# Transformer layer: two Strassen FFNs, gated attention-convolution mixer, cross-attention, final norm

A Trainium2 kernel in Tile, and a series of changes to it. Each change is traced through the code, then its result is given.

The kernel runs one layer on 512 tokens of width 1024: an FFN, a mixer that gates attention heads and a short convolution, cross-attention to a memory of 256 tokens, a second FFN and a final norm. Matrix products run on TensorE from hi and lo float32r parts, three matmuls per product; ScalarE makes the hi part, VectorE the lo part, and the FFNs use a seven-product Strassen scheme driven by `Plan`. The mixer and cross-attention are a list of steps that `run` traces while it loads weight blocks into `x1` tiles and splits them ahead of use. SBUF tiles come from tags with a fixed number of slots, such as eight for `A`, four for `x1` and 43 for `a` in the mixer phase, and all matmul outputs share eight `ps` banks. The framework derives waits from tile accesses, and a slot passes on when the last access of its tile is done.

## The inputs

The reference program's inputs, by name, type and shape:

~~~text
x: float32 [1, 512, 1024]
mem: float32 [1, 256, 1024]
g_ffn1: float32 [1024]
w_ffn1_gu: float32 [1024, 5632]
w_ffn1_down: float32 [2816, 1024]
g_mix: float32 [1024]
w_in: float32 [1024, 8192]
b_gate: float32 [2048]
conv_w: float32 [3, 1024]
w_conv_out: float32 [1024, 1024]
w_attn_out: float32 [1024, 1024]
w_o: float32 [1024, 1024]
g_cross: float32 [1024]
g_mem: float32 [1024]
w_cq: float32 [1024, 1024]
w_ckv: float32 [1024, 2048]
w_co: float32 [1024, 1024]
g_ffn2: float32 [1024]
w_ffn2_gu: float32 [1024, 5632]
w_ffn2_down: float32 [2816, 1024]
g_final: float32 [1024]
~~~

## The kernel

This version passes the check below. Parts that the changes do not touch are left out, as marked.

~~~python
from contextlib import ExitStack, contextmanager
import concourse.bass as bass
import concourse.tile as tile
from concourse import mybir
from concourse._compat import with_exitstack
from concourse.masks import make_identity
F32 = mybir.dt.float32
F32R = mybir.dt.float32r
I32 = mybir.dt.int32
AF = mybir.ActivationFunctionType
ALU = mybir.AluOpType
AX = mybir.AxisListType
P = 128
S = 512
D = 1024
KC = D // P
M = 256
FF = 2816
FC = FF // P
HEADS = 8
XH = 4
EPS = 1e-6
G_FFN1, G_MIX, G_CROSS, G_MEM, G_FFN2 = (8 * i for i in range(5))
B_GC, B_GS = 40, 48
CW = 56
NCONST = 80
BLOCKS = tuple((n, min(512, FF - n)) for n in range(0, FF, 512))
def _pairs():
    out = []
    for n, w in BLOCKS:
        c, m = n // P, w // P // 2
        out += [(c + j, c + m + j) for j in range(m)]
    return out
PAIRS = _pairs()
UP = (1, 2, 5, 3, 6, 7, 4)
DOWN = (1, 5, 6, 3, 7, 2, 4)
BANK = {1: "A", 2: "B", 3: "C", 4: "A", 5: "C", 6: "A", 7: "A"}
OPENS = (1, 2, 5)
SIDE = (1, 2, 4, 7, 6, 5, 3)
WIDE = 1408
AHEAD = 2
UNITS_AHEAD, LOADS_AHEAD = 4, 5
@with_exitstack
def layer_kernel(ctx, tc, xt, xr, memt, consts, g_final, w_gu1, w_dn1, w_dt1, w_qk, w_v, w_cx, w_cb, w_gate,
                 w_mix, w_o, w_ck, w_cv, w_cq, w_co, w_gu2, w_dn2, w_dt2, out):
    nc = tc.nc
    cpool = ctx.enter_context(tc.tile_pool(name="cpool", bufs=1))
    spool = ctx.enter_context(tc.tile_pool(name="spool", bufs=4))
    psum = ctx.enter_context(tc.tile_pool(name="psum", bufs=8, space=bass.MemoryType.PSUM))
    dram = ctx.enter_context(tc.tile_pool(name="dram", bufs=1, space=bass.MemoryType.DRAM))
    kept = ctx.enter_context(tc.tile_pool(name="kept", bufs=1))
    KEPT = dict(x1=((P, 1024), 4), whi=((P, 1024), 3), wlo=((P, 1024), 3), E=((P, 4, S), 2), A=((P, S), 8),
                first=((P, 1024), 2))
    pools = {}
    def kept_tile(tag, dt=F32):
        shape, n = KEPT[tag]
        return kept.tile(list(shape), dt, tag=tag, name=nm(tag), bufs=n)
    @contextmanager
    def phase(**bufs):
        with ExitStack() as s:
            for name, n in bufs.items():
                pools[name] = s.enter_context(tc.tile_pool(name=nm(name), bufs=n, reuse_waits="tile"))
            yield
    names = {}
    def nm(base):
        names[base] = names.get(base, 0) + 1
        return f"{base}{names[base]}"
    def act_tile(dt=F32):
        return pools["a"].tile([P, S], dt, tag="a", name=nm("a"))
    def front():
        out = [(kept_tile("A", F32R), kept_tile("A", F32R)) for _ in range(4)]
        for _ in range(2):
            t = kept_tile("E", F32R)
            out += [(t[:, 0, :], t[:, 1, :]), (t[:, 2, :], t[:, 3, :])]
        return out
    def wide_tile(dt=F32):
        return pools["a"].tile([P, WIDE], dt, tag="Z", name=nm("w"), bufs=3)
    def bank(shape=(P, S)):
        return psum.tile(list(shape), F32, tag="ps", name=nm("ps"))
    def zbank():
        return psum.tile([P, S], F32, tag="ps", name=nm("z"))
    cst = cpool.tile([P, NCONST], F32, name="cst")
    def col(base, i):
        return cst[:, base + i:base + i + 1]
    ident = cpool.tile([P, P], F32, name="ident")
    ones = cpool.tile([P, P], F32, name="ones")
    nc.gpsimd.memset(ones, 1.0)
    scratch = spool.tile([P, 1], F32, tag="scratch", name="scratch", bufs=1)
    nc.scalar.activation(scratch, ones[:, :1], AF.Copy)
    warm = zbank()
    for _ in range(8):
        nc.tensor.matmul(warm[:, :P], ones, ones, start=True, stop=True)
    make_identity(nc, ident)
    def mul(out_, a, b):
        nc.vector.tensor_tensor(out=out_, in0=a, in1=b, op=ALU.mult)
    def split_hi(hi, src, scale=None):
        if scale is None:
            nc.scalar.activation(hi, src, AF.Copy)
        else:
            nc.scalar.activation(hi, src, AF.Copy, scale=scale)
    def split_lo(lo, src, hi, scale=None):
        if scale is None:
            nc.vector.tensor_tensor(out=lo, in0=src, in1=hi.bitcast(F32), op=ALU.subtract)
        else:
            nc.vector.scalar_tensor_tensor(out=lo, in0=src, scalar=scale, in1=hi.bitcast(F32),
                                           op0=ALU.mult, op1=ALU.subtract)
    def split(src, scale=None, room=None):
        hi, lo = room or (act_tile(F32R), act_tile(F32R))
        split_hi(hi, src, scale)
        split_lo(lo, src, hi, scale)
        return hi, lo
    def split_narrow(src, scale=None):
        t = act_tile(F32R)
        hi, lo = t[:, :M], t[:, M:]
        split_hi(hi, src, scale)
        split_lo(lo, src, hi, scale)
        return hi, lo
    def split_some(src, c):
        hi = act_tile(F32R)
        lo = act_tile(F32R)
        split_hi(hi[:, c], src[:, c])
        split_lo(lo[:, c], src[:, c], hi[:, c])
        return hi, lo
    def mm3(ps, wh, wl, xh, xl, first, last, **kw):
        nc.tensor.matmul(ps, wh, xh, start=first, stop=False, **kw)
        nc.tensor.matmul(ps, wh, xl, start=False, stop=False, **kw)
        nc.tensor.matmul(ps, wl, xh, start=False, stop=last, **kw)
    prog = []
    def step(fn, block=None, half=0, width=P):
        prog.append((fn, block, half, width))
    def run():
        order = [n for n, s in enumerate(prog) if s[1] is not None]
        blocks = []
        for n in order:
            if not any(b is prog[n][1] for b in blocks):
                blocks.append(prog[n][1])
        raws, parts = [], {}
        def load():
            block = blocks[len(raws)]
            raws.append([])
            for half in range(2):
                raw = kept_tile("x1")
                nc.sync.dma_start(out=raw, in_=block[:, half * 1024:(half + 1) * 1024])
                raws[-1].append(raw)
        def prepare(n):
            _, block, half, width = prog[n]
            at = next(i for i, b in enumerate(blocks) if b is block)
            while len(raws) < min(at + 2, len(blocks)):
                load()
            hi, lo = kept_tile("whi", F32R), kept_tile("wlo", F32R)
            src = raws[at][half]
            split_hi(hi, src)
            split_lo(lo, src, hi)
            parts[n] = tuple(t.rearrange("p (k c) -> p k c", c=width) for t in (hi, lo))
        ready = used = 0
        for n, (fn, block, _, _) in enumerate(prog):
            want = 0 if n == 0 else used + 1 if block is None else used + 1 + AHEAD
            while ready < min(want, len(order)):
                prepare(order[ready])
                ready += 1
            if block is None:
                fn()
            else:
                fn(*parts.pop(n))
                used += 1
        prog.clear()
    held = []
    def evacuate(fn):
        if held:
            held.append(fn)
        else:
            fn()
    def hold():
        held.append(None)
    def release():
        fns = held[1:]
        held.clear()
        for fn in fns:
            fn()
    def tile_step(block, half, xs, evac, n=S, k0=0, ktot=KC, box=None):
        box = {} if box is None else box
        def fn(hi, lo):
            nk = hi.shape[1]
            if k0 == 0:
                box["ps"] = bank((P, n))
            ps = box["ps"]
            for k in range(nk):
                mm3(ps, hi[:, k, :], lo[:, k, :], *xs[k0 + k], k0 + k == 0, k0 + k == ktot - 1)
            if k0 + nk == ktot:
                evacuate(lambda: evac(ps))
        step(fn, block, half)
    def rows_steps(blocks, xs, ntok, evac):
        ps = {}
# ... lines 194 to 208 left out
    class Norm:
        def __init__(self, n=S, room=act_tile):
            self.n, self.acc, self.room = n, None, room
        def square(self, h):
            sq = self.room()[:, :self.n]
            nc.scalar.activation(sq, h, AF.Square)
            return sq
        def add(self, h):
            sq = self.square(h)
            if self.acc is None:
                self.acc = sq
            else:
                nc.vector.tensor_tensor(out=self.acc, in0=self.acc, in1=sq, op=ALU.add)
        def reduce(self, last=None):
            nt = self.n // P
            ps = zbank()
            parts = [self.acc] if last is None else [self.acc, last]
            for part in parts:
                for t in range(nt):
                    nc.tensor.matmul(ps[:, t:t + 1], part[:, t * P:(t + 1) * P], ones[:, 0:1],
                                     start=part is self.acc and t == 0, stop=part is parts[-1],
                                     skip_group_check=True)
            self.newton(ps[:, :nt])
        def newton(self, sums):
            nt = self.n // P
            v = spool.tile([P, nt], F32, tag="nv", name=nm("nv"))
            nc.vector.tensor_scalar(out=v, in0=sums, scalar1=1.0 / D, scalar2=EPS, op0=ALU.mult, op1=ALU.add)
            yi = spool.tile([P, nt], I32, tag="nyi", name=nm("nyi"))
            nc.vector.tensor_scalar(out=yi, in0=v.bitcast(I32), scalar1=1, scalar2=None,
                                    op0=ALU.logical_shift_right)
            y0 = spool.tile([P, nt], I32, tag="ny0", name=nm("ny0"))
            nc.vector.tensor_scalar(out=y0, in0=yi, scalar1=-1.0, scalar2=float(0x5F3759DF),
                                    op0=ALU.mult, op1=ALU.add)
            y = y0.bitcast(F32)
            for _ in range(3):
                a = spool.tile([P, nt], F32, tag="na", name=nm("na"))
                nc.vector.scalar_tensor_tensor(out=a, in0=y, scalar=-0.5, in1=y, op0=ALU.mult, op1=ALU.mult)
                b = spool.tile([P, nt], F32, tag="nb", name=nm("nb"))
                nc.vector.tensor_tensor(out=b, in0=a, in1=v, op=ALU.mult)
                y2 = spool.tile([P, nt], F32, tag="ny", name=nm("ny"), bufs=8)
                nc.vector.scalar_tensor_tensor(out=y2, in0=b, scalar=1.5, in1=y, op0=ALU.add, op1=ALU.mult)
                y = y2
            self.cols = y
        def diagonal(self):
            self.dg = act_tile(F32R), act_tile(F32R)
            for t in range(self.n // P):
                hi, lo = (d[:, t * P:(t + 1) * P] for d in self.dg)
                y = self.cols[:, t:t + 1]
                nc.vector.tensor_scalar(out=hi, in0=ident, scalar1=y, scalar2=None, op0=ALU.mult)
                nc.vector.scalar_tensor_tensor(out=lo, in0=ident, scalar=y, in1=hi.bitcast(F32),
                                               op0=ALU.mult, op1=ALU.subtract)
        def spread(self, copy=None):
            ps = zbank()[:, :self.n]
            for i, d in enumerate(self.dg):
                nc.tensor.matmul(ps, ones_r, d[:, :self.n], start=i == 0, stop=i == 1)
            self.row = act_tile()[:, :self.n]
            if copy is None:
                nc.vector.tensor_copy(out=self.row, in_=ps)
            else:
                copy(self.row, ps)
        def spread_and_release(self):
            self.diagonal()
            self.spread()
            release()
    class Unit:
        def __init__(self, fn, need=-1):
            self.fn, self.need, self.parts = fn, need, None
    class Plan:
        def __init__(self):
            self.steps, self.units, self.loads, self.loaded = [], [], [], 0
        def step(self, fn):
            self.steps.append((fn, None))
        def load(self, fn):
            self.loads.append(fn)
            return len(self.loads) - 1
        def unit(self, fn, need):
            self.units.append(Unit(fn, need))
            return self.units[-1]
        def start_loads(self, upto):
            while self.loaded < min(upto, len(self.loads)):
                self.loads[self.loaded]()
                self.loaded += 1
        def run(self):
            made = 0
            place = {id(u): n for n, u in enumerate(self.units)}
            for fn, last in self.steps:
                if last is not None:
                    while made < min(place[id(last)] + 1 + UNITS_AHEAD, len(self.units)):
                        x = self.units[made]
                        self.start_loads(x.need + 1 + LOADS_AHEAD)
                        x.parts = x.fn()
                        made += 1
                fn()
    class Weights:
        STARTS = {"x1": 0, "x2": 3, "x3": 2}
        def __init__(self, plan, tiles, n, chain, tags):
            self.plan, self.src, self.n, self.t, self.at, self.chain, self.tags = plan, tiles, n, {}, {}, chain, tags
            self.size = [q[0].shape[-1] for q in tiles]
        def load(self, x, u):
            def fn():
                t = weight_tile(self.tags[x] + ("b" if u >= 4 and x != "x2" else ""))[:, :self.size[u]]
                nc.sync.dma_start(out=t, in_=self.src[u][self.STARTS[x]])
                self.t[x, u] = t
            self.at[x, u] = self.plan.load(fn)
        EARLY = {1: ("x1", 1), 2: ("x2", None), 5: ("x1", "x3", "x1"), 3: ("x3", 1), 6: ("x1", "x1", "x2"),
                 7: ("x3", None), 4: ("x2", None)}
        LATE = {**EARLY, 2: ("x2", "x2", "x1"), 6: ("x1", None), 4: ("x1", None)}
        DMA_ONLY = {**EARLY, 5: ("x1", 2), 6: ("x1", 3), 4: ("x1", None)}
        def unit(self, i, u):
            tiles = [x for x in self.chain[i] if isinstance(x, str)]
            return self.plan.unit(lambda: self.make(i, u), max(self.at[x, u] for x in tiles))
        def make(self, i, u):
# ... lines 321 to 332 left out
            return [(hi[:, j:j + self.n], lo[:, j:j + self.n]) for j in range(0, m, self.n)]
    def mm_strassen(ps, sides, units, first, last, **kw):
        parts = [x for u in units for x in u.parts]
        for k, ((ah, al), (bh, bl)) in enumerate(zip(sides, parts)):
            nc.tensor.matmul(ps, ah, bh, start=first and k == 0, stop=False, **kw)
            nc.tensor.matmul(ps, ah, bl, start=False, stop=False, **kw)
            nc.tensor.matmul(ps, al, bh, start=False, stop=last and k == len(parts) - 1, **kw)
    xbufs = dict(x1b=2, x2=3, x3=4, x3b=2, whib=2, wlob=2)
    parity = {"n": 0}
    def weight_tile(tag, dt=F32):
        if tag in KEPT:
            return kept_tile(tag, dt)
        return pools["w"].tile([P, 1024], dt, tag=tag, name=nm(tag), bufs=xbufs[tag])
    def side_tile(dt=F32R):
        return pools["s"].tile([P, 1024], dt, tag="side", name=nm("s"))
    def up(g, r, w_gu, begin, source, norm):
        plan, parts = Plan(), {}
        spilled = dram.tile([P, 7, len(PAIRS), 256], F32, name=nm("spilled"))
        negr = spool.tile([P, 4], F32, tag="negr", name=nm("negr"))
        def half(t):
            return t.rearrange("p (k c) -> p k c", c=256)
        box = {}
        def operands():
            x = box["x"] = [kept_tile("E") for _ in range(2)]
            box["a11"], box["a21"], box["a12"], box["a22"] = (x[k][:, :, s:s + 256] for k in range(2) for s in (0, 256))
            return x
        def scale(ks):
            for k in ks:
                x = box["x"][k // 4][:, k % 4, :]
                nc.scalar.activation(x, source[k] if source else x, AF.Copy, scale=col(g, k))
# ... lines 363 to 375 left out
            def sum_(out, a, b, op):
                nc.gpsimd.tensor_tensor(out=out, in0=a, in1=b, op=op)
# ... lines 378 to 392 left out
            def copy(key, ps, scale, func=AF.Copy):
                a[key] = kept_tile("A")[:, :n]
                nc.scalar.activation(a[key], ps, func, scale=scale)
            def fused(out, ps, scale):
                nc.vector.scalar_tensor_tensor(out=out, in0=ps, scalar=scale, in1=out, op0=ALU.mult, op1=ALU.add)
# ... lines 398 to 432 left out
        for b, (_, n) in enumerate(BLOCKS):
            per = 1024 // n
            units = 4 // per
            w = Weights(plan, [[w_gu[row + q * units + u] for q in range(4)] for u in range(units)], n,
                        Weights.EARLY if b else Weights.DMA_ONLY,
                        dict(x1="x2" if b == 1 else "x1", x2="x2" if b > 1 else "x1", x3="x3"))
            row += 4 * units
            for x in w.STARTS:
                for u in range(units):
                    w.load(x, u)
            a, evac = evac_of(n)
            turns = dict(zip((1, 2), late)) if late is not None else {}
            if b == 0:
                plan.step(lambda: begin(plan, operands()))
            banks = {}
            def product(i, us, t, banks, n, evac):
                opens, name = i in OPENS, (BANK[i], t)
                if opens:
                    banks[name] = bank((P, n))
                ps = banks[name]
                sides = [tuple(x[:, k * 256 + t * P:k * 256 + (t + 1) * P] for x in parts[i]) for k in range(4)]
                mm_strassen(ps, sides, us, opens, True, skip_group_check=not opens)
                evac(i, t, ps)
            for p, i in enumerate(UP):
# ... lines 457 to 471 left out
    def down(spilled, res, w_dn, w_dt, before, done, between={}):
        plan, n = Plan(), len(PAIRS)
        tiles = [[w_dn[q * (n // 2) + u] for q in range(4)] for u in range(n // 2)] + [[w_dt[q] for q in range(4)]]
        w = Weights(plan, tiles, 512, Weights.LATE, dict(x1="x3", x2="x2", x3="x1"))
        banks = {}
        def side(i, a, m):
            box = {}
            def load():
                box["raw"] = side_tile(F32)[:, :m * 256]
                nc.sync.dma_start(out=box["raw"], in_=spilled[:, SIDE.index(i), a:a + m, :].rearrange("p n c -> p (n c)"))
            def make():
                sign = -1.0 if i == 6 else None
                hi, lo = (side_tile(F32R)[:, :m * 256] for _ in range(2))
                split_hi(hi, box["raw"], sign)
                split_lo(lo, box["raw"], hi, sign)
                return hi, lo
            return plan.unit(make, plan.load(load))
        def evac(i, t, ps):
            t2 = t + 2
            tok, half, f = {1: (t, 0, 0.5), 2: (t, 0, 0.5), 5: (t2, 1, -0.5), 3: (t, 1, -0.5), 6: (t, 1, -0.5),
                            7: (t2, 1, -0.5), 4: (t2, 0, 0.5)}[i]
            o = res(tok, half)
            nc.vector.scalar_tensor_tensor(out=o, in0=ps.rearrange("p (m c) -> p m c", c=P), scalar=f, in1=o,
                                           op0=ALU.mult, op1=ALU.add)
            done(i, t)
        def product(i, sd, us, a, m, t):
            opens, name = i in OPENS, (BANK[i], t)
            if opens and a == 0:
                banks[name] = bank()
            ps = banks[name]
            sides = [tuple(x[:, k * 256 + t * P:k * 256 + (t + 1) * P] for x in sd.parts) for k in range(m)]
            mm_strassen(ps, sides, us, opens and a == 0, a + m == n, skip_group_check=not opens)
            if a + m == n:
                evac(i, t, ps)
        cuts = list(range(0, n, 4))
        order = [(i, a) for i in DOWN[:2] for a in cuts[:-1]] + [(i, cuts[-1]) for i in DOWN[:2]]
        order += [(i, a) for i in DOWN[2:] for a in cuts]
        for place, (i, a) in enumerate(order):
            if place == 0:
                plan.step(before)
            m = min(a + 4, n) - a
            sd = side(i, a, m)
            us = []
            for u in range(a // 2, (a + m + 1) // 2):
                for x, first in (("x1", 1), ("x3", 5), ("x2", 2)):
                    if i == first:
                        w.load(x, u)
                us.append(w.unit(i, u))
            for t in range(2):
                plan.steps.append((lambda i=i, sd=sd, us=us, a=a, m=m, t=t: product(i, sd, us, a, m, t), us[-1]))
            if (i, a) in between:
                plan.step(between[i, a])
        plan.run()
    h_all = cpool.tile([P, KC, S // P, P], F32, name="h")
    h = [h_all[:, k].rearrange("p t c -> p (t c)") for k in range(KC)]
    def residual(tok, half):
        return h_all[:, 4 * half:4 * half + 4, tok, :]
    r1, rm = Norm(), Norm()
    xm, room = [None] * KC, []
    def load_x(plan, x):
        order = []
        def start(fn):
            if order:
                with tc.issue_after(order[-1].ins):
                    order.append(fn())
            else:
                order.append(fn())
        def quarter(k, s_):
            start(lambda: nc.sync.dma_start(out=x[k][:, :, s_:s_ + 256],
                                            in_=xt[4 * k:4 * k + 4, :, s_:s_ + 256].rearrange("k p s -> p k s")))
        nc.gpsimd.dma_start(out=cst, in_=consts)
        quarter(0, 0)
        plan.start_loads(2)
        quarter(1, 0)
        plan.start_loads(4)
        quarter(0, 256)
        quarter(1, 256)
        plan.start_loads(6)
        nc.sync.dma_start(out=h_all, in_=xr)
    def squares_of(tok, half, sums):
        sq = side_tile(F32)[:, :S]
        nc.scalar.activation(sq.rearrange("p (k c) -> p k c", c=P), residual(tok, half), AF.Square,
                             accum_out=sums[:, 4 * half + tok:4 * half + tok + 1])
    def add_halves(sums, n=4):
        both = spool.tile([P, n], F32, tag="both", name=nm("both"))
        nc.vector.tensor_tensor(out=both, in0=sums[:, :n], in1=sums[:, 4:4 + n], op=ALU.add)
        return both
    def norm1():
        sums = spool.tile([P, 8], F32, tag="sums1", name="sums0", bufs=2)
        for tok in range(4):
            for half in range(2):
                squares_of(tok, half, sums)
        r1.newton(add_halves(sums))
    turned = {}
    def turn_tokens(ms, ts):
        for m in ms:
            if m not in turned:
                turned[m] = bank()
        for t in ts:
            for m in ms:
                nc.tensor.transpose(out=turned[m][:, t * P:(t + 1) * P], in_=h_all[:, m, t, :], identity=ident)
    def split_turned(ms):
        for m in ms:
            ps = turned.pop(m)
            xm[m] = split(ps, col(G_MIX, m), room[(m + 4) % KC])
            nc.scalar.activation(h[m], ps, AF.Copy)
    with phase(s=12, w=1):
        spilled = up(G_FFN1, r1, w_gu1, load_x, None, norm1)
        sums = spool.tile([P, 8], F32, tag="sums1", name="sums1", bufs=2)
        def squares(i, t):
            part = {2: (t, 0), 3: (t, 1), 7: (t + 2, 1), 4: (t + 2, 0)}.get(i)
            if part is not None:
                squares_of(*part, sums)
        def upper():
            room.extend(front())
            for m in range(4, KC):
                turn_tokens([m], range(4))
                split_turned([m])
        down(spilled, residual, w_dn1, w_dt1, lambda: None, squares,
             {(2, 8): upper, (4, 4): lambda: turn_tokens(range(4), (0, 1))})
        rm.newton(add_halves(sums))
    mixer_pools = phase(a=43, c=1)
    mixer_pools.__enter__()
    fence = pools["c"].tile([P, S], F32, name="fence")
    ceil = pools["c"].tile([P, S], F32, name="ceil")
    ones_r = pools["c"].tile([P, P], F32R, name="ones_r")
    negones = pools["c"].tile([P, P], F32R, name="negones")
    negtri = pools["c"].tile([P, P], F32R, name="negtri")
    nc.vector.tensor_scalar(out=ones_r, in0=ones, scalar1=1.0, scalar2=None, op0=ALU.mult)
    def late_constants():
        nc.gpsimd.memset(fence, 1.0)
        nc.gpsimd.affine_select(out=fence[:, :P], in_=fence[:, :P], pattern=[[1, P]], compare_op=ALU.is_gt,
                                fill=0.0, base=0, channel_multiplier=-1)
        nc.gpsimd.affine_select(out=fence[:, 2 * P:], in_=fence[:, 2 * P:], pattern=[[1, 2 * P]],
                                compare_op=ALU.is_gt, fill=0.0, base=-P, channel_multiplier=-1)
        tri = act_tile()[:, :P]
        nc.gpsimd.affine_select(out=tri, in_=ones, pattern=[[-1, P]], compare_op=ALU.is_ge, fill=0.0,
                                base=0, channel_multiplier=1)
        nc.vector.tensor_scalar(out=negones, in0=ones, scalar1=-1.0, scalar2=None, op0=ALU.mult)
        nc.vector.tensor_scalar(out=negtri, in0=tri, scalar1=-1.0, scalar2=None, op0=ALU.mult)
        nc.vector.tensor_scalar(out=ceil, in0=fence, scalar1=1.0e4, scalar2=-1.0e4, op0=ALU.mult, op1=ALU.add)
    row2 = act_tile()
    qk = {}
    def ev_q(hd, ps):
        f = act_tile()
        nc.vector.scalar_tensor_tensor(out=f, in0=ps, scalar=float(P) ** -0.5, in1=rm.row,
                                       op0=ALU.mult, op1=ALU.mult)
        qk["q", hd] = split(f)
    def ev_k(hd, ps):
        f = act_tile()
        mul(f, ps, rm.row)
        qk["k", hd] = split(f)
    qk_blocks = [w_qk[hd] for hd in range(HEADS)]
    def q_step(hd):
        tile_step(qk_blocks[hd], 0, xm, lambda ps: ev_q(hd, ps))
    def k_step(hd):
        tile_step(qk_blocks[hd], 1, xm, lambda ps: ev_k(hd, ps))
    vs = {}
    def values(half):
        def ev(t, ps):
            vs[half, t] = split(ps, rm.cols[:, t:t + 1])
        rows_steps(w_v[half], xm, 4, ev)
    places = {0: (0, slice(0, S), slice(0, S)), 1: (1, slice(P, S), slice(P, S)),
# ... lines 635 to 640 left out
    def scores(hd):
# ... lines 642 to 653 left out
        for b in (2, 1, 0):
            tb = t[:, regions[b]]
            nc.vector.scalar_tensor_tensor(out=tb, in0=z[b][:, spans[b]], scalar=0.0, in1=tb,
                                           op0=ALU.max, op1=ALU.add)
            f = fenced[b]
            mul(tb[:, :f], tb[:, :f], fence[:, :f])
# ... lines 660 to 662 left out
        later = act_tile()
        nc.vector.tensor_tensor(out=later[:, 256:], in0=t[:, 896:1152], in1=t[:, 1152:], op=ALU.add)
        after1 = split_some(later, slice(256, S))
        nc.vector.tensor_tensor(out=later[:, 256:], in0=later[:, 256:], in1=t[:, 640:896], op=ALU.add)
        nc.vector.tensor_copy(out=later[:, P:256], in_=t[:, S:640])
        after0 = split_some(later, slice(P, S))
        sps[hd] = t, (hi, lo), (after0, after1)
    av = {}
    def sticks(hd):
        z = zs.pop(hd)
        t, sp, after = sps.pop(hd)
        for b in (2, 1, 0):
            if b == 2:
                sums = [(slice(256, S), negtri, sp, slice(1152, WIDE)), (slice(0, 256), negones, sp, slice(1152, WIDE)),
                        (slice(0, 256), negtri, sp, slice(896, 1152))]
            else:
                c = slice((b + 1) * P, S)
                sums = [(c, negones, after[b], c), (spans[b], negtri, sp, regions[b])]
            for co, lhs, src, ci in sums:
                for part in range(2):
                    nc.tensor.matmul(z[b][:, co], lhs, src[part][:, ci], start=False,
                                     stop=part == 1 and lhs is negtri, skip_group_check=True)
            f = slice(spans[b].start, spans[b].start + fenced[b])
# ... lines 686 to 691 left out
    def gather(hd, late):
# ... lines 693 to 700 left out
        if late:
            f = act_tile()
            nc.scalar.activation(f, y, AF.Copy)
            ys.append(f)
        else:
            ys.append(split(y))
    cv = {}
    def ev_cc(ps):
        cv["t"] = act_tile()
        mul(cv["t"], ps, row2)
    def ev_cx(c, ps):
        p = cv["t"]
        mul(p, ps, p)
        s = act_tile()
        nc.vector.tensor_scalar(out=s, in0=p, scalar1=col(CW, 16 + c), scalar2=None, op0=ALU.mult)
        nc.vector.scalar_tensor_tensor(out=s[:, 1:], in0=p[:, :S - 1], scalar=col(CW, 8 + c), in1=s[:, 1:],
                                       op0=ALU.mult, op1=ALU.add)
        nc.vector.scalar_tensor_tensor(out=s[:, 2:], in0=p[:, :S - 2], scalar=col(CW, c), in1=s[:, 2:],
                                       op0=ALU.mult, op1=ALU.add)
        mul(s, s, rm.row)
        cv["s"] = s
    def ev_cb(late, ps):
        s = cv["s"]
        mul(s, ps, s)
        yc.append(s if late else split(s))
    gates = {}
    def ev_gate(m, j, ps, sig=True):
        t = act_tile()
        mul(t, ps, rm.row)
        gates[m, j] = t
        if sig:
            sigmoid(m, j)
    def sigmoid(m, j):
        nc.scalar.activation(gates[m, j], gates[m, j], AF.Sigmoid, bias=col((B_GC, B_GS)[j], m))
    gate_blocks = [w_gate[m] for m in range(KC)]
    def gate_step(m, j, sig=True):
        tile_step(gate_blocks[m], j, xm, lambda ps: ev_gate(m, j, ps, sig))
    LATE = 5
    step(hold)
    first = {}
    def first_part(j, ks, hi=None, lo=None):
        if hi is not None:
            first[j] = bank(), hi, lo
        ps, hi, lo = first[j]
        for k in ks:
            mm3(ps, hi[:, k, :], lo[:, k, :], *xm[k], k == 4, k == 3)
        if ks[0] == 0:
            evacuate(lambda: (ev_q, ev_k)[j](0, ps))
    step(lambda: turn_tokens(range(4), (2,)))
    step(lambda hi, lo: first_part(0, range(4, KC), hi, lo), qk_blocks[0], 0)
    def lower():
        turn_tokens(range(4), (3,))
        split_turned(range(4))
# ... lines 754 to 756 left out
    step(lambda: first_part(1, range(4)))
    step(rm.spread_and_release)
    step(late_constants)
    step(lambda: mul(row2, rm.row, rm.row))
    values(0)
    cb_blocks = [w_cb[i] for i in range(KC // 2)]
    for hd in range(HEADS):
        late = hd < LATE
        step(lambda hd=hd: scores(hd))
        if hd < HEADS - 1:
            q_step(hd + 1)
            k_step(hd + 1)
        else:
            gate_step(0, 0, False)
            gate_step(0, 1, False)
        cx = w_cx[hd]
        tile_step(cx, 0, xm, ev_cc)
        step(lambda hd=hd: sticks(hd))
        tile_step(cx, 1, xm, lambda ps, hd=hd: ev_cx(hd, ps))
        tile_step(cb_blocks[hd // 2], hd % 2, xm, lambda ps, late=late: ev_cb(late, ps))
        step(lambda hd=hd, late=late: gather(hd, late))
        if hd == 3:
            values(1)
    step(lambda: (sigmoid(0, 0), sigmoid(0, 1)))
    def split_late(i):
        for lst in (ys, yc):
            t = kept_tile("first", F32R) if i == 0 else None
            lst[i] = split(lst[i], room=None if t is None else (t[:, :S], t[:, S:]))
    for m in range(1, KC):
        gate_step(m, 0)
        gate_step(m, 1)
        if m - 1 < LATE:
            step(lambda i=m - 1: split_late(i))
    mg = []
    def ev_conv_out(m, ps):
        mul(gates[m, 0], gates[m, 0], ps)
    def ev_attn_out(m, ps):
        g, f = gates.pop((m, 1)), gates.pop((m, 0))
        mul(g, g, ps)
        nc.vector.tensor_tensor(out=f, in0=f, in1=g, op=ALU.add)
        mg.append(split(f))
    for m in range(KC):
        block = w_mix[m]
        tile_step(block, 0, yc, lambda ps, m=m: ev_conv_out(m, ps))
        tile_step(block, 1, ys, lambda ps, m=m: ev_attn_out(m, ps))
    xc, rc = [], Norm()
    def after_mixer(m, ps):
        nc.vector.tensor_tensor(out=h[m], in0=ps, in1=h[m], op=ALU.add)
        if not xc:
            room[:] = front()
        xc.append(split(h[m], col(G_CROSS, m), room[m]))
        rc.add(h[m])
    mx, rmem = [], Norm(M)
    def load_mem():
        for half in range(2):
            t = kept_tile("x1").rearrange("p (k c) -> p k c", c=M)
            nc.sync.dma_start(out=t, in_=memt[:, half * 1024:(half + 1) * 1024].rearrange("p (k c) -> p k c", c=M))
            mx.append(t)
    def split_mem():
        raw = list(mx)
        mx.clear()
        for k in range(KC):
            t = raw[k // 4][:, k % 4, :]
            mx.append(split_narrow(t, col(G_MEM, k)))
            rmem.add(t)
    for i in range(KC // 2):
        block = w_o[i]
        for j in range(2):
            tile_step(block, j, mg, lambda ps, m=2 * i + j: after_mixer(m, ps))
            if i == 0 and j == 0:
                step(load_mem)
# ... lines 828 to 834 left out
    def scales():
        rc.reduce()
        for name, f in (("pos", float(M) ** -0.5), ("neg", -float(M) ** -0.5)):
            scl[name] = spool.tile([P, 4], F32, tag=name, name=name, bufs=1)
            nc.vector.tensor_scalar(out=scl[name], in0=rc.cols, scalar1=f, scalar2=None, op0=ALU.mult)
    def ev_ck(ps):
        f = act_tile()[:, :M]
        mul(f, ps, rmem.row)
        kts.append(split_narrow(f))
    for u in range(XH):
        block = w_ck[u]
        for j in range(2):
            tile_step(block, j, mx, ev_ck, n=M)
            if u == 0 and j == 0:
                step(rmem.spread_and_release)
# ... lines 850 to 852 left out
    def ev_cq(c, ps):
        cq[c] = split(ps)
    cq_blocks = [w_cq[u] for u in range(XH)]
    def cq_steps(hd):
        for j in range(2):
            tile_step(cq_blocks[hd], j, xc, lambda ps, c=2 * hd + j: ev_cq(c, ps))
    def softmax(hd):
        for two in range(2):
# ... lines 861 to 867 left out
            mxt = spool.tile([P, 2], F32, tag="mxt", name=nm("mxt"))
            nc.vector.reduce_max(out=mxt, in_=sc.rearrange("p (i m) -> p i m", m=M), axis=AX.X)
            nb = spool.tile([P, 2], F32, tag="nb1", name=nm("nb1"))
            mul(nb, mxt, scl["neg"][:, 2 * two:2 * two + 2])
            e = act_tile()
            sm = spool.tile([P, 2], F32, tag="sm", name=nm("sm"))
            for i in range(2):
                nc.scalar.activation(e[:, i * M:(i + 1) * M], sc[:, i * M:(i + 1) * M], AF.Exp, bias=nb[:, i:i + 1],
                                     scale=scl["pos"][:, 2 * two + i:2 * two + i + 1], accum_out=sm[:, i:i + 1])
            rec = spool.tile([P, 2], F32, tag="rec", name=nm("rec"))
            nc.vector.reciprocal(out=rec, in_=sm)
# ... lines 879 to 882 left out
    def turn(hd):
        pt = [bank(), bank()]
        for t in range(4):
            for mc in range(2):
                nc.tensor.transpose(out=pt[mc][:, t * P:(t + 1) * P], in_=es[hd, t][:, mc * P:(mc + 1) * P],
                                    identity=ident)
        pts[hd] = [split(ps) for ps in pt]
    def mix(hd):
        for c in range(2):
            po = bank()
            dcol = hd * 2 + c
            vc = slice((dcol % 4) * P, (dcol % 4 + 1) * P)
            for mc in range(2):
                vh, vl = vm[dcol // 4, mc]
                mm3(po, vh[:, vc], vl[:, vc], *pts[hd][mc], mc == 0, mc == 1)
            os_[dcol] = split(po)
    def cross_values(half):
        def ev(t, ps):
            vm[half, t] = split(ps, rmem.cols[:, t:t + 1])
        rows_steps(w_cv[half], mx, 2, ev)
    cq_steps(0)
# ... lines 904 to 919 left out
    step(lambda: mix(3))
    rf = Norm(room=lambda: kept_tile("A"))
    def after_cross(m, ps):
        nc.vector.tensor_tensor(out=h[m], in0=ps, in1=h[m], op=ALU.add)
        rf.add(h[m])
    for i in range(KC // 2):
        block = w_co[i]
        for j in range(2):
            tile_step(block, j, os_, lambda ps, m=2 * i + j: after_cross(m, ps))
    run()
    mixer_pools.__exit__(None, None, None)
    with phase(s=12, w=1):
        spilled = up(G_FFN2, rf, w_gu2, lambda plan, x: None, h, rf.reduce)
        gain = kept_tile("E").rearrange("p k c -> p (k c)")[:, :D]
        nc.sync.dma_start(out=gain, in_=g_final.partition_broadcast(P))
        sums2 = spool.tile([P, 8], F32, name="sums2", bufs=1)
        def turn_back():
            for m in range(KC):
                ps = bank()
                for t in range(4):
                    nc.tensor.transpose(out=ps[:, t * P:(t + 1) * P], in_=h[m][:, t * P:(t + 1) * P],
                                        identity=ident)
                nc.scalar.activation(h[m], ps, AF.Copy)
        def squares2(i, t):
            part = {2: (t, 0), 3: (t, 1), 7: (t + 2, 1), 4: (t + 2, 0)}.get(i)
            if part is not None:
                squares_of(*part, sums2)
            if i in (2, 4):
                finish(part[0])
        def finish(tok):
            ro = Norm(P)
            both = spool.tile([P, 1], F32, tag="both", name=nm("both"))
            nc.vector.tensor_tensor(out=both, in0=sums2[:, tok:tok + 1], in1=sums2[:, 4 + tok:5 + tok], op=ALU.add)
            ro.newton(both)
            for half in (1, 0):
                c = slice(half * 512, (half + 1) * 512)
                o, gh = residual(tok, half), gain[:, c].rearrange("p (k c) -> p k c", c=P)
                if half:
                    mul(o, o, gh)
                    nc.scalar.activation(o, o, AF.Copy, scale=ro.cols)
                else:
                    nc.vector.scalar_tensor_tensor(out=o, in0=o, scalar=ro.cols, in1=gh, op0=ALU.mult,
                                                   op1=ALU.mult)
                nc.sync.dma_start(out=out[tok][:, c].rearrange("p (k c) -> p k c", c=P), in_=o)
        down(spilled, residual, w_dn2, w_dt2, turn_back, squares2)
def _tiles(w):
    import numpy as np
    k, n = w.shape
    return np.ascontiguousarray(
        w.reshape(k // P, P, n // 256, 2, P).transpose(2, 1, 3, 0, 4).reshape(n // 256, P, -1))
def _paired(a, b):
    import numpy as np
    k, n = a.shape
    both = np.stack([w.reshape(k // P, P, n // P, P).transpose(2, 1, 0, 3) for w in (a, b)], axis=2)
    return np.ascontiguousarray(both.reshape(n // P, P, -1))
def _quads(w, k1, k2, n1, n2, two):
    import numpy as np
    out = []
    for ks, (n, m) in ((k1, n1), (k1, n2), (k2, n2), (k2, n1)):
        q = np.stack([w[c * P:(c + 1) * P, n:n + m] for c in ks])
        out.append(q.reshape(len(ks) // two, two, P, m).transpose(0, 2, 1, 3).reshape(-1, P, two * m))
    return np.concatenate(out)
def _up(w):
    import numpy as np
    k1, k2 = range(KC // 2), range(KC // 2, KC)
    return np.concatenate([_quads(w, k1, k2, (n, m), (FF + n, m), 1024 // m) for n, m in BLOCKS])
def _down(w):
    k1, k2 = ([p[i] for p in PAIRS] for i in range(2))
    even = len(PAIRS) // 2 * 2
    return (_quads(w, k1[:even], k2[:even], (0, 512), (512, 512), 2),
            _quads(w, k1[even:], k2[even:], (0, 512), (512, 512), 1))
def _halves(w):
    import numpy as np
    n = w.shape[1] // 512
    return np.ascontiguousarray(w.reshape(2, 4, P, n, 512).transpose(3, 0, 2, 1, 4).reshape(n, 2, P, 2048))
def kernel(**inputs):
# ... lines 996 to 1000 left out
    def chan(a):
        return a.reshape(-1, P).T
# ... lines 1003 to 1033 left out
    for name, a in arrays.items():
        a = np.ascontiguousarray(a)
        feed[f"in_{name}"] = a
        args.append(nc.dram_tensor(f"in_{name}", a.shape, mybir.dt.from_np(a.dtype), kind="ExternalInput").ap())
    args.append(nc.dram_tensor("out_t", (S // P, P, D), F32, kind="ExternalOutput").ap())
    with tile.TileContext(nc) as tc:
        layer_kernel(tc, *args)
    r = run_bass_kernel_spmd(nc, [feed], core_ids=[0])
    return np.ascontiguousarray(r.results[0]["out_t"]).reshape(1, S, D)
~~~

## The check

Each version is built for the chip and then run in the instruction-level simulator with its race detector on. The run must end, and the outputs must be finite and agree with the reference within bounds. A version can fail by a data race (a PSUM bank conflict among them), a semaphore race, a deadlock, NaN or inf, wrong values, a read of memory that it has not written, or a refusal by the build. The simulator fills memory that was never written with NaN and refuses most reads of bytes that still belong to an earlier tile. Tile gives a tile its slot at its first write; tiles of one tag take their slots in the order in which the code first writes them, while other ready work may be reordered; a deadlock over slots is found when the kernel is built.

## Change 1, to the kernel above

~~~diff
--- before.py
+++ after.py
@@ -526,6 +526,8 @@
     h = [h_all[:, k].rearrange("p t c -> p (t c)") for k in range(KC)]
     def residual(tok, half):
         return h_all[:, 4 * half:4 * half + 4, tok, :]
+    def token(tok):
+        return h_all[:, :, tok, :]
     r1, rm = Norm(), Norm()
     xm, room = [None] * KC, []
     def load_x(plan, x):
@@ -941,11 +943,14 @@
                                         identity=ident)
                 nc.scalar.activation(h[m], ps, AF.Copy)
         def squares2(i, t):
-            part = {2: (t, 0), 3: (t, 1), 7: (t + 2, 1), 4: (t + 2, 0)}.get(i)
-            if part is not None:
-                squares_of(*part, sums2)
+            tok, half = {2: (t, 0), 3: (t, 1), 7: (t + 2, 1), 4: (t + 2, 0)}.get(i, (None, None))
+            if tok is None:
+                return
+            sq = kept_tile("A")
+            nc.scalar.activation(sq.rearrange("p (k c) -> p k c", c=P), residual(tok, half), AF.Square,
+                                 accum_out=sums2[:, 4 * half + tok:4 * half + tok + 1])
             if i in (2, 4):
-                finish(part[0])
+                finish(tok)
         def finish(tok):
             ro = Norm(P)
             both = spool.tile([P, 1], F32, tag="both", name=nm("both"))
~~~

The change adds an unused view `token` and has `squares2` write its squares into a `kept_tile("A")` instead of calling `squares_of`, which uses a `side_tile`. Two things are to be checked: whether earlier holders of the eight `A` slots, from `rf` and `up`, have their last readers before `squares2` needs them, and whether both `sums2` columns of a token are written before `finish` reads them.

`rf` takes eight `A` tiles in `after_cross`. Seven end as `in1` of the add, and `rf.acc` is last read by the matmuls of `rf.reduce`, handed to `up`. The tiles of `copy` sit in `a`, a local of `up`; `down` receives only `spilled`. This `down` has no `between`, so no `front()` runs and its only `A` tiles are the eight of `squares2`. `up` is traced before `squares2` and `finish` run and needs no result of theirs, so every earlier holder drains without them. Each new `sq` has one access, its writer, and frees its slot when that ends. Its 512 columns match the 4 by 128 of `residual(tok, half)`.

The column is `4 * half + tok`. `DOWN` visits 3, 7, 2, 4: product 3 writes columns 4 and 5, 7 writes 6 and 7, 2 writes 0 and 1, 4 writes 2 and 3. `finish(tok)` follows only 2 and 4, and reads `tok` and `4 + tok`. Both writes precede that read in the code, and the accesses to `sums2` order the add behind them. `token` issues nothing.

Verdict: it passes the check.

Result: the version passed the check.

## Change 2, on top of change 1

~~~diff
--- before.py
+++ after.py
@@ -550,20 +550,14 @@
         quarter(1, 256)
         plan.start_loads(6)
         nc.sync.dma_start(out=h_all, in_=xr)
-    def squares_of(tok, half, sums):
-        sq = side_tile(F32)[:, :S]
-        nc.scalar.activation(sq.rearrange("p (k c) -> p k c", c=P), residual(tok, half), AF.Square,
-                             accum_out=sums[:, 4 * half + tok:4 * half + tok + 1])
-    def add_halves(sums, n=4):
-        both = spool.tile([P, n], F32, tag="both", name=nm("both"))
-        nc.vector.tensor_tensor(out=both, in0=sums[:, :n], in1=sums[:, 4:4 + n], op=ALU.add)
-        return both
+    def squares_of(tok, sums):
+        sq = side_tile(F32)
+        nc.scalar.activation(sq.rearrange("p (k c) -> p k c", c=P), token(tok), AF.Square, accum_out=sums[:, tok:tok + 1])
     def norm1():
-        sums = spool.tile([P, 8], F32, tag="sums1", name="sums0", bufs=2)
+        sums = spool.tile([P, 4], F32, tag="sums1", name="sums0", bufs=2)
         for tok in range(4):
-            for half in range(2):
-                squares_of(tok, half, sums)
-        r1.newton(add_halves(sums))
+            squares_of(tok, sums)
+        r1.newton(sums)
     turned = {}
     def turn_tokens(ms, ts):
         for m in ms:
@@ -579,11 +573,11 @@
             nc.scalar.activation(h[m], ps, AF.Copy)
     with phase(s=12, w=1):
         spilled = up(G_FFN1, r1, w_gu1, load_x, None, norm1)
-        sums = spool.tile([P, 8], F32, tag="sums1", name="sums1", bufs=2)
+        sums = spool.tile([P, 4], F32, tag="sums1", name="sums1", bufs=2)
         def squares(i, t):
-            part = {2: (t, 0), 3: (t, 1), 7: (t + 2, 1), 4: (t + 2, 0)}.get(i)
-            if part is not None:
-                squares_of(*part, sums)
+            tok = {2: t, 4: t + 2}.get(i)
+            if tok is not None:
+                squares_of(tok, sums)
         def upper():
             room.extend(front())
             for m in range(4, KC):
@@ -591,7 +585,7 @@
                 split_turned([m])
         down(spilled, residual, w_dn1, w_dt1, lambda: None, squares,
              {(2, 8): upper, (4, 4): lambda: turn_tokens(range(4), (0, 1))})
-        rm.newton(add_halves(sums))
+        rm.newton(sums)
     mixer_pools = phase(a=43, c=1)
     mixer_pools.__enter__()
     fence = pools["c"].tile([P, S], F32, name="fence")
@@ -782,8 +776,7 @@
     step(lambda: (sigmoid(0, 0), sigmoid(0, 1)))
     def split_late(i):
         for lst in (ys, yc):
-            t = kept_tile("first", F32R) if i == 0 else None
-            lst[i] = split(lst[i], room=None if t is None else (t[:, :S], t[:, S:]))
+            lst[i] = split(lst[i])
     for m in range(1, KC):
         gate_step(m, 0)
         gate_step(m, 1)
~~~

The change makes `squares_of` square a whole token into one column of `sums`, drops `add_halves`, and has `split_late` always take its tiles from `act_tile`. Two things are to be checked: whether all eight chunks of `token(tok)` hold finished token-major values whenever `squares` reads them, before and after `upper`, and whether tag `a` has enough slots for every split in `split_late` beside the live `gates`.

`token(tok)` spans chunks 0 to 7 of `h_all`. `norm1` reads them as loaded from `xr`. At product 2, tokens 0 and 1 have both halves finished, half 1 by product 3, and `upper` comes after. Product 4 follows `upper`, where `nc.scalar.activation(h[m], ps, AF.Copy)` for m = 4 to 7 has overwritten chunks 4 to 7 with their transposes. Tokens 2 and 3 thus sum channel-major values there: a fault of wrong values, visible only when the kernel runs.

The build meets the other place first. `LATE = 5` leaves indices 0 to 4 of `ys` and `yc` as single tiles until `split_late`. At `split_late(4)` tag `a` holds 12 `gates` (m = 0 to 5), `rm.row`, 14 pairs (indices 0 to 3 and 5 to 7, two lists) and two unsplit tiles: 12 + 1 + 28 + 2 = 43.

The `hi` of `ys[4]` needs one more. Gates and pairs free only behind `w_mix` matmuls that need all of `ys` or all of `yc`; `rm.row` waits for gates whose tiles come later in the tag; `ys[4]` and `yc[4]` wait for their splits. No slot frees: deadlock.

Verdict: it deadlocks.

Result: the version deadlocked.

~~~text
DeadlockException: Deadlock detected!
Tile a172_5809 (needed by I-5811, InstActivation from kernel.py::98) is waiting for a slot of tag 'a' of pool 'a1' (bufs=43); all of that tag's slots are held by a112_4898, a113_4899, a114_4915, a115_4916, a129_5162, a130_5163, a131_5179, a132_5180, a138_5259, a139_5290, a142_5414, a143_5415, a144_5431, a145_5432, a146_5470, a147_5502, a148_5505, a149_5506, a150_5509, a151_5510, a152_5546, a153_5578, a154_5581, a155_5582, a156_5585, a157_5586, a158_5622, a159_5654, a160_5657, a161_5658, a162_5661, a163_5662, a164_5698, a165_5730, a166_5733, a167_5734, a168_5737, a169_5738, a170_5774, a171_5806 [cut]
Tile whi139_5987 (needed by I-5989, InstActivation from kernel.py::98) is waiting for a slot of tag 'whi' of pool 'kept' (bufs=3); all of that tag's slots are held by whi136_5889, whi137_5921, whi138_5957.
[cut]
~~~

## Change 3, to the kernel above

~~~diff
--- before.py
+++ after.py
@@ -91,6 +91,14 @@
     for _ in range(8):
         nc.tensor.matmul(warm[:, :P], ones, ones, start=True, stop=True)
     make_identity(nc, ident)
+    last = {}
+    def dma(out_, in_, queue="sync", **kw):
+        engine = getattr(nc, queue)
+        if queue in last:
+            with tc.issue_after(last[queue].ins):
+                last[queue] = engine.dma_start(out=out_, in_=in_, **kw)
+        else:
+            last[queue] = engine.dma_start(out=out_, in_=in_, **kw)
     def mul(out_, a, b):
         nc.vector.tensor_tensor(out=out_, in0=a, in1=b, op=ALU.mult)
     def split_hi(hi, src, scale=None):
@@ -140,7 +148,7 @@
             raws.append([])
             for half in range(2):
                 raw = kept_tile("x1")
-                nc.sync.dma_start(out=raw, in_=block[:, half * 1024:(half + 1) * 1024])
+                dma(raw, block[:, half * 1024:(half + 1) * 1024])
                 raws[-1].append(raw)
         def prepare(n):
             _, block, half, width = prog[n]
~~~

The change adds a helper `dma` that issues each transfer under `tc.issue_after` the previous one on its queue, and uses it for the block loads in `run`. Two things are to be checked: whether the added edges agree with the order in which `x1` slots are freed and taken, `load_mem` included, and whether `split_hi` and `split_lo` still wait for each `raw` to land.

`load` is called block by block, and each call writes two `x1` tiles. Tiles of one tag are first written in code order, so a later load takes its slot after an earlier one even with no edge. `last` is filled only by `dma`, which only `load` calls, always on `nc.sync`; every edge therefore ties a load to the one before it, the same direction. `load_mem` keeps its plain `nc.sync.dma_start`, gets no edge and never enters `last`. Its two tiles lie between two loads in the tag, and an edge spanning it agrees with that order. A `raw` is freed by its own `split_hi` and `split_lo`, which need no later load, so the four slots gain no circle.

`split_hi` reads `raw` on ScalarE and `split_lo` on VectorE. `issue_after` adds a NoSync edge between issues; it replaces no wait. The Trainium skill, "DMA: Bandwidth & Descriptors", says that queue order does not order completion and that data has landed at the full semaphore count. Both splits still wait for that completion through their access to `raw`.

Verdict: it passes the check.

Result: the version passed the check.

## Change 4, to the kernel above

~~~diff
--- before.py
+++ after.py
@@ -780,8 +780,7 @@
     step(lambda: (sigmoid(0, 0), sigmoid(0, 1)))
     def split_late(i):
         for lst in (ys, yc):
-            t = kept_tile("first", F32R) if i == 0 else None
-            lst[i] = split(lst[i], room=None if t is None else (t[:, :S], t[:, S:]))
+            lst[i] = split(lst[i])
     for m in range(1, KC):
         gate_step(m, 0)
         gate_step(m, 1)
~~~

The change makes `split_late` take the hi and lo tiles for index 0 of `ys` and `yc` from `act_tile`, as for the other indices, instead of from tag `first`. Two things are to be checked: whether the 43 slots of tag `a` suffice for every `split_late` beside the live `gates` and `rm.row`, and whether the pairs of `ys[0]` and `yc[0]` stay intact until their last `w_mix` matmul.

`LATE = 5` leaves `ys[0]` to `ys[4]` and `yc[0]` to `yc[4]` as one `act_tile` each; heads 5 to 7 store pairs. `split_late(i)` follows the two gates of m = i + 1, and per list takes two tiles before it frees the single one. After the gates of m = 5, with i = 0 to 3 split, tag `a` holds 12 `gates` (m = 0 to 5), `rm.row`, 14 pairs (indices 0 to 3 and 5 to 7 of both lists) and the unsplit `ys[4]` and `yc[4]`: 12 + 1 + 28 + 2 = 43. The `hi` of `ys[4]` is the forty-fourth.

The pairs of index 0 are written once and stay live until the `w_mix` matmuls of m = 7. They stay intact, and so keep four slots.

Those matmuls on `ys` need all eight entries, `ys[4]` included, those on `yc` need `yc[4]` split as well, and `gates` free only in `ev_attn_out` behind the matmuls on `ys`. `rm.row` is still read by `ev_gate` for m = 6 and 7, whose tiles come later in the tag. The single `ys[4]` waits for this split, `yc[4]` for the next. No slot can free, so the build deadlocks.

Verdict: it deadlocks.

Result: the version deadlocked.

~~~text
DeadlockException: Deadlock detected!
Tile a172_5829 (needed by I-5831, InstActivation from kernel.py::98) is waiting for a slot of tag 'a' of pool 'a1' (bufs=43); all of that tag's slots are held by a112_4918, a113_4919, a114_4935, a115_4936, a129_5182, a130_5183, a131_5199, a132_5200, a138_5279, a139_5310, a142_5434, a143_5435, a144_5451, a145_5452, a146_5490, a147_5522, a148_5525, a149_5526, a150_5529, a151_5530, a152_5566, a153_5598, a154_5601, a155_5602, a156_5605, a157_5606, a158_5642, a159_5674, a160_5677, a161_5678, a162_5681, a163_5682, a164_5718, a165_5750, a166_5753, a167_5754, a168_5757, a169_5758, a170_5794, a171_5826 [cut]
Tile whi139_6007 (needed by I-6009, InstActivation from kernel.py::98) is waiting for a slot of tag 'whi' of pool 'kept' (bufs=3); all of that tag's slots are held by whi136_5909, whi137_5941, whi138_5977.
[cut]
~~~
